# A change to a kernel

A Trainium2 kernel in raw Bass. Each change is traced through the code before it is run; then its result is given, and at the end why.

## The inputs

From the reference program:

~~~python
D_MODEL = 2048
BATCH = 1
SEQ = 1024
DEPTH = 1
CHUNK = 64
EPS = 1e-6
S5_WIDTH = D_MODEL // 2
S5_GROUP = 16
S5_GROUPS = S5_WIDTH // S5_GROUP
S5_STATE = 64
S5_DT_MIN = 1e-3
S5_DT_MAX = 1e-1
RET_HEADS = 8
RET_WIDTH = D_MODEL // 2
RET_V_HEAD = RET_WIDTH // RET_HEADS
RET_QK_HEAD = RET_V_HEAD // 2
RET_QK = RET_HEADS * RET_QK_HEAD
ROPE_BASE = 10000.0
COL_SIZES = (S5_WIDTH, S5_WIDTH, RET_QK, RET_QK, RET_WIDTH, RET_WIDTH, D_MODEL, D_MODEL)
IN_COLS = 2 * S5_WIDTH + 2 * RET_QK + 2 * RET_WIDTH + 2 * D_MODEL
SPLIT_IDX = (S5_WIDTH,
             2 * S5_WIDTH,
             2 * S5_WIDTH + RET_QK,
             2 * S5_WIDTH + 2 * RET_QK,
             2 * S5_WIDTH + 2 * RET_QK + RET_WIDTH,
             2 * S5_WIDTH + 2 * RET_QK + 2 * RET_WIDTH,
             2 * S5_WIDTH + 2 * RET_QK + 2 * RET_WIDTH + D_MODEL)
kernel_name = "hybrid_s5_retention_gated_block"
_drawn_inputs = setup_inputs
def setup_inputs(seed: int = 0) -> dict:
    key = jax.random.key(seed)
    ks = jax.random.split(key, 20)
    f32 = jnp.float32
    nrm = lambda k, s: jax.random.normal(k, s, f32)
    x = nrm(ks[0], (BATCH, SEQ, D_MODEL))
    norm_pre = 1.0 + 0.01 * nrm(ks[1], (DEPTH, D_MODEL))
    w_in = nrm(ks[2], (DEPTH, D_MODEL, IN_COLS)) * D_MODEL ** -0.5
    lam_re = -0.5 + 0.01 * nrm(ks[3], (DEPTH, S5_GROUPS, S5_STATE))
    lam_im = (math.pi * jnp.arange(S5_STATE, dtype=f32))[None, None, :] + 0.01 * nrm(ks[4], (DEPTH, S5_GROUPS, S5_STATE))
    log_step = jax.random.uniform(ks[5], (DEPTH, S5_GROUPS), f32, math.log(S5_DT_MIN), math.log(S5_DT_MAX))
    s5_b_re = nrm(ks[6], (DEPTH, S5_GROUPS, S5_STATE, S5_GROUP)) * (2 * S5_GROUP) ** -0.5
    s5_b_im = nrm(ks[7], (DEPTH, S5_GROUPS, S5_STATE, S5_GROUP)) * (2 * S5_GROUP) ** -0.5
    s5_c_re = nrm(ks[8], (DEPTH, S5_GROUPS, S5_GROUP, S5_STATE)) * (2 * S5_STATE) ** -0.5
    s5_c_im = nrm(ks[9], (DEPTH, S5_GROUPS, S5_GROUP, S5_STATE)) * (2 * S5_STATE) ** -0.5
    s5_d = nrm(ks[10], (DEPTH, S5_WIDTH))
    w_glu = nrm(ks[11], (DEPTH, S5_WIDTH, S5_WIDTH)) * S5_WIDTH ** -0.5
    b_glu = 0.01 * nrm(ks[12], (DEPTH, S5_WIDTH))
    w_proj_s5 = nrm(ks[13], (DEPTH, S5_WIDTH, D_MODEL)) * S5_WIDTH ** -0.5
    w_proj_ret = nrm(ks[14], (DEPTH, RET_WIDTH, D_MODEL)) * RET_WIDTH ** -0.5
    w_out = nrm(ks[15], (DEPTH, D_MODEL, D_MODEL)) * D_MODEL ** -0.5
    norm_post = 1.0 + 0.01 * nrm(ks[16], (DEPTH, D_MODEL))
    return {"x": x, "norm_pre": norm_pre, "w_in": w_in, "lam_re": lam_re, "lam_im": lam_im,
            "log_step": log_step, "s5_b_re": s5_b_re, "s5_b_im": s5_b_im, "s5_c_re": s5_c_re,
            "s5_c_im": s5_c_im, "s5_d": s5_d, "w_glu": w_glu, "b_glu": b_glu,
            "w_proj_s5": w_proj_s5, "w_proj_ret": w_proj_ret, "w_out": w_out, "norm_post": norm_post}
def setup_inputs(seed=0):
    import zlib
    import numpy as np
    out = dict(_drawn_inputs(seed))
    spreads = {}
    factors = {'norm_pre': 10.707,
     'lam_re': 64.0,
     'lam_im': 17.397,
     'log_step': 18.164,
     's5_b_re': 34.561,
     's5_b_im': 33.483,
     's5_c_re': 34.828,
     's5_c_im': 35.524,
     'b_glu': 28.37,
     'norm_post': 46.858}
    for name, (base, spread) in spreads.items():
        noise = np.random.default_rng([zlib.crc32(name.encode()), seed]).standard_normal(out[name].shape)
        drawn = base * np.exp(spread * noise) if base else spread * noise
        out[name] = __import__('jax').numpy.asarray(drawn.astype(out[name].dtype))
    for name, factor in factors.items():
        out[name] = (out[name] * factor).astype(out[name].dtype)
    return out
~~~

## The kernel

This version passes the check below. Parts that the changes do not touch are left out, as marked.

~~~python
import math
from contextlib import ExitStack
import numpy as np
import concourse.bass as bass
from concourse import mybir
F32 = mybir.dt.float32
F32R = mybir.dt.float32r
I32 = mybir.dt.int32
ALU = mybir.AluOpType
ACT = mybir.ActivationFunctionType
AX_X = mybir.AxisListType.X
P = 128
# ... lines 13 to 21 left out
QK_HEAD = V_HEAD // 2
ROPE_BASE = 10000.0
HALF = SEQ // 2
COLS = 512
# ... lines 26 to 28 left out
BLOCK = 128
# ... lines 30 to 33 left out
TILES = (8, 8, 8, 8, 8, 8, 8, 4, 8, 8, 4, 4, 4, 4, 8, 8)
BASE = tuple(7 * sum(TILES[:g]) for g in range(len(TILES) + 1))
# ... lines 36 to 38 left out
GU, GV, GZR, GZS, GGS0, GQK, GGS1, GGLU, GGR0, GGR1, GWS0, GWS1, GWR0, GWR1, GO0, GO1 = range(16)
ROWS_OUT = (GV, GO0, GO1)
ORDER = tuple((0, 5, 1, 2, 3, 4, 6) if g == GU else tuple(range(7)) for g in range(len(TILES)))
OP_BASE = {GU: 0, GO0: 56, GGLU: 112, GWS0: 140, GWR0: 168}
# ... lines 43 to 57 left out
def step_of(g, p, k):
    return BASE[g] + ORDER[g].index(p) * TILES[g] + k
def ended(s):
    if not 0 <= s < STEPS:
        return None
    g, p, k = place(s)
    return (g, p) if k == TILES[g] - 1 else None
# ... lines 65 to 77 left out
def a_loads(s):
    return (s - 7 * 8 * (1 if s < BASE[GO0] else 2)) // A_RING + 1
# ... lines 80 to 83 left out
    return k if TILES[g] == 8 else 4 + k
def bz_before(g):
    return sum(t // 4 for t in TILES[:g]) + (g > GU)
# ... lines 87 to 93 stand in the diff
    return dve_before(g) + dve_takes(g).index(p) + 1
def bx_count(g, k):
    return loads_until(g, k) + (k < 4)
GATE_AT = {GWS0: (20, 24, 30, 36), GWS1: (20, 24, 30, 36), GWR0: (20, 28, 32, 40), GWR1: (20, 23, 27, 31)}
ADD_AT = {GWS0: (20, 24, 30, 36), GWS1: (20, 24, 30, 36), GWR0: (24, 36, 38, 42), GWR1: (21, 24, 28, 32)}
GATE_STEP = {BASE[GWS0 + n // 4] + GATE_AT[GWS0 + n // 4][n % 4]: n for n in range(16)}
ADD_STEP = {BASE[GWS0 + n // 4] + ADD_AT[GWS0 + n // 4][n % 4]: n for n in range(16)}
def loads_until(g, k):
    return sum(t > k for t in TILES[:g + 1])
def build_program(nc, x, xT, wstream, gain_in, gain_out, b_glu, lam_re, lam_im, log_step,
                  b_ri, b_ir, c_ri, c_ir, d_rep, signs, eye, ones, dmat, zeta, xi,
                  gdec, rope, aops, spill, vrows, turned, m1d, m1p, m2d, m3d, out):
    with ExitStack() as ctx:
# ... lines 107 to 120 left out
        eye_sb = sb("eye_sb", [P, P])
        ones_sb = sb("ones_sb", [P, P])
# ... lines 123 to 131 left out
        rstd_out = sb("rstd_out", [P, 8])
# ... lines 133 to 137 left out
        psum = ctx.enter_context(nc.psum_tensor("psum", [P, 8, COLS], F32))
# ... lines 139 to 197 left out
        o_row = area(0, 16384).rearrange("p (i n) -> p i n", i=8)
        gain_row = area(16384, 2048)
        x_ring = area(18432, 4096).rearrange("p (s n) -> p s n", s=2)
        x_sum_rows = {0: x_ring[:, 0, :], 1: x_ring[:, 1, :], 4: by[:, 0:4, :].rearrange("p k m -> p (k m)"),
# ... lines 202 to 215 left out
        std_ready, rstd_ready = sem("std_ready"), sem("rstd_ready")
# ... lines 217 to 223 left out
        step_done = sem("step_done")
        act_evac, dve_evac, half_evac = sem("act_evac"), sem("dve_evac"), sem("half_evac")
# ... lines 226 to 261 left out
        out_squared, gained = sem("out_squared"), sem("gained")
        rows_normed, out_std = sem("rows_normed"), sem("out_std")
        rows_loaded = [sem(f"rows_loaded{n}") for n in range(2)]
        late_loaded = sem("late_loaded")
        rows_ready, out_stored = sem("rows_ready"), sem("out_stored")
        bank_done, row_scaled, row_added = sem("bank_done"), sem("row_scaled"), sem("row_added")
        block = ctx.enter_context(nc.Block())
        def half_row(n):
            return slice(D_MODEL // 2 * n, D_MODEL // 2 * (n + 1))
        def kept(b):
            return keep[:, b, :]
        def kept_4(b):
            return keep[:, b, :].rearrange("p (n m) -> p n m", n=4)
# ... lines 275 to 297 left out
        def main_banks(g):
            a = 4 * (g % 2)
            return psum[:, a:a + 4, :]
        def side_banks(g):
            a = 4 - 4 * (g % 2)
            return psum[:, a:a + 4, :]
# ... lines 304 to 326 left out
        def op_block(first, n=4):
# ... lines 328 to 333 left out
        def _(sp):
# ... lines 335 to 337 left out
            def load_x(q):
                i, first = q // 4, 4 * (q % 4)
# ... lines 340 to 346 left out
            def load_b11(g, k):
                if g:
                    last = TILES[g - 1] - 1
                    sp.wait_ge(split, 2 * (step_of(g - 1, 6, min(k, last)) + 1))
                sp.dma_start(bx[:, k, :], weights(g, 0, 0, k)).then_inc(bx_loaded[k], 16)
            def load_b12(g, k):
                if g:
                    last = TILES[g - 1] - 1
                    sp.wait_ge(split, 2 * (step_of(g - 1, 4, min(k, last)) + 1))
                sp.dma_start(by[:, k, :], weights(g, 0, 1, k)).then_inc(by_loaded[k], 16)
            def load_b22(g, k):
                if g == GU:
                    sp.wait_ge(split, 2 * (step_of(g, 5, k) + 1))
                else:
                    last = TILES[g - 1] - 1
                    sp.wait_ge(split, 2 * (step_of(g - 1, 6, min(k, last)) + 1))
                sp.dma_start(bz[:, k, :], weights(g, 1, 1, k)).then_inc(bz_loaded[k], 16)
            def load_b21(g, k):
                at = b21_slot(g, k)
                if g == GU:
                    sp.wait_ge(summed, sums_before(g, 4, k) + 1)
                    sp.wait_ge(split, 2 * (step_of(g, 3, k) + 1))
                elif TILES[g] == 8:
                    sp.wait_ge(split, 2 * (step_of(g, 4, k) + 1))
                else:
                    sp.wait_ge(split, 2 * (step_of(g - 1, 6, at if TILES[g - 1] == 8 else k) + 1))
                sp.dma_start(bz[:, at, :], weights(g, 1, 0, k)).then_inc(bz_loaded[at], 16)
            def store_ops(g, p):
                for n in range(2):
                    ks = slice(4 * n, 4 * n + 4)
                    whole = m_t if g == GO0 else h_t
                    if p in (A11, A12, A22):
                        i, first = (1, 8) if p == A22 else (0, 8 if p == A12 else 0)
                        src = whole[:, i, first + 4 * n:first + 4 * n + 4, :]
                        if g == GU:
                            sp.wait_ge(h_ready, h_order(i, first + 4 * n + 3) + 1)
# ... lines 383 to 457 left out
            def load_table(n):
                if n == 0:
                    sp.wait_ge(gz_ready, 4)
                dst, src = ((area(16384, 1024), dmat), (zeta_sb, zeta), (xi_sb, xi))[n]
                sp.dma_start(dst, src).then_inc(qkv_loaded, 16)
# ... lines 463 to 483 left out
            for s in range(STEPS):
# ... lines 485 to 577 left out
                    sp.dma_start(rope_last[:, 0:2], rope[1]).then_inc(rope_loaded, 16)
                if g == GGS1 and at == 17:
                    for b in range(4):
# ... lines 581 to 588 stand in the diff
                        sp.wait_ge(kept_stored[b], store_until(GQK, b))
                if g == GGR0 and 24 <= at < 54:
                    for n in range(32 * (at - 24) // 30, 32 * (at - 23) // 30):
                        load_qk(n)
                if g == GGR0 and 24 <= at < 56 and at % 4 == 0:
                    load_v((at - 24) // 4)
                if g == GGR1 and at in (16, 19, 22, 25):
# ... lines 596 to 602 left out
                    first = A21_RET if (i, c) == (1, 0) else OP_BASE[GWR0] + 4 * ((A11, A12), (A11, A22))[i][c]
                    sp.dma_start(y_r[:, i, c, :].rearrange("p (k m) -> p k m", k=4), op_block(first)).then_inc(yr_loaded, 16)
# ... lines 605 to 609 left out
                if g == GO0 and at == 44:
                    sp.wait_ge(op_stored[S4], 64)
                    sp.dma_start(gain_row, gain_out).then_inc(gain_row_loaded, 16)
                if g == GO1 and at == 8:
                    sp.wait_ge(op_stored[S4], 64)
                    for n in range(2):
                        sp.dma_start(x_sum_rows[n], x[n]).then_inc(rows_loaded[n], 16)
                if g == GO1 and at == 16:
                    sp.dma_start(out[2], x[2]).then_inc(late_loaded, 16)
                if g == GO1 and at in (44, 46):
                    n = at // 2 - 22
                    sp.wait_ge(split, 2 * (step_of(g, 4, TILES[g] - 1) + 1))
                    sp.wait_ge(rows_loaded[n], 48)
                    sp.dma_start(x_sum_rows[4 - n], x[4 - n]).then_inc(rows_loaded[n], 16)
                if g == GO1 and at == 48:
                    sp.wait_ge(gained, 4)
                    sp.wait_ge(out_squared, 16)
                    sp.wait_ge(rows_loaded[0], 64)
                    sp.dma_start(x_sum_rows[7], x[7]).then_inc(rows_loaded[0], 16)
                if g == GO1 and at in (53, 55):
                    n = (at - 43) // 2
                    sp.wait_ge(split, 2 * (step_of(g, 5, TILES[g] - 1) + 1))
# ... lines 632 to 640 stand in the diff
            for dst, src in ((ones_sb[:, :], ones), (sign_sb[:, :], signs), (d_sb, d_rep), (eye_sb[:, :], eye),
                             (bglu_sb[:, :], b_glu), (gdec_sb[:, :], gdec)):
                pool.dma_start(dst, src).then_inc(consts_loaded, 16)
# ... lines 644 to 753 left out
            pool.wait_ge(split, 2 * BASE[GV])
# ... lines 755 to 780 left out
            def load_zr(n):
                i, first = n // 4, BLOCK * (n % 4)
# ... lines 783 to 789 left out
            for n in range(BLOCKS):
                pool.wait_ge(z_scaled, 2 * n + 2)
                i, first = n // 4, BLOCK * (n % 4)
# ... lines 793 to 804 left out
            for n, row in enumerate((2, 2)):
                pool.wait_ge(row_scaled, n + 1)
# ... lines 807 to 810 left out
        def _(act):
            A = nc.scalar
# ... lines 813 to 815 left out
            def square_row(n):
                act.wait_ge((rows_loaded[0], rows_loaded[1], late_loaded, gain_row_loaded)[n % 4], 16 * (n // 4 + 1))
                A.activation(x_rows[n], x_rows[n], ACT.Square, accum_out=x_sum[:, n:n + 1]).then_inc(squared, 1)
            def root(i):
                act.wait_ge(squared, 8 - 4 * i)
                src = x_sum[:, 4 - 4 * i:8 - 4 * i]
                A.activation(x_rstd[:, i, :], src, ACT.Sqrt, scale=1.0 / D_MODEL, bias=eps_sb[:, 0:1]).then_inc(std_ready, 1)
            def take_norm(i):
                act.wait_ge(sums_done, 2 - i)
                A.activation(rstd[i], psum[:, 5 - 4 * i, :], ACT.Copy).then_inc(std_ready, 1)
                if i == 0:
                    A.activation(rstd_step, psum[:, 5, :].rearrange("p (c t) -> p t c", t=STEP), ACT.Copy).then_inc(std_ready, 1)
# ... lines 828 to 833 stand in the diff
            def heads(s):
                g, p, k = place(s)
                r = s % RING
                gain = 1.0
                if g == GU:
# ... lines 839 to 845 left out
                    elif p == A22:
# ... lines 847 to 856 left out
                if s >= RING:
                    act.wait_ge(step_done, s - RING + 1)
                A.activation(a_hi[:, r, :], left(s), ACT.Copy, scale=gain).then_inc(head, 1)
# ... lines 860 to 867 left out
                A.activation(b_hi[:, r, :], right(s), ACT.Copy).then_inc(head, 1)
            def free(b, g):
# ... lines 870 to 895 left out
                else:
                    act.wait_ge(gained, 4)
                    act.wait_ge(out_squared, 16)
            def take_first():
                act.wait_ge(step_done, step_of(GU, 0, TILES[GU] - 1) + 1)
                for n in range(4):
                    A.activation(by_step(kept(3))[:, n], token_as_step(product_banks(GU, 0))[:, n], ACT.Copy).then_inc(raw_taken, 1)
            def evacuate(g, p):
                act.wait_ge(step_done, step_of(g, p, TILES[g] - 1) + 1)
                b = {0: 0, 1: 1, 2: 2, 4: 3, 5: 0, 6: 3}[p]
                free(b, g)
                banks = product_banks(g, p)
                func = ACT.Copy
                if p == 6:
                    func = {GZR: ACT.Silu, GZS: ACT.Silu, GGS0: ACT.Sigmoid, GGS1: ACT.Sigmoid,
                            GGR0: ACT.Sigmoid, GGR1: ACT.Sigmoid}.get(g, ACT.Copy)
                if p == 6 and g == GGLU:
                    for n in range(4):
                        done = A.activation(kept_4(b)[:, n, :], banks[:, n, :], ACT.Sigmoid, bias=bglu_sb[:, n:n + 1])
                    done.then_inc(act_evac, 1)
                elif p == 6 and g in HALVES:
                    A.activation(kept_4(b)[:, 0:2], banks[:, 0:2], func).then_inc(half_evac, 1)
                    A.activation(kept_4(b)[:, 2:4], banks[:, 2:4], func).then_inc(act_evac, 1)
                else:
                    A.activation(kept_view(g, b), bank_view(g, banks), func).then_inc(act_evac, 1)
            def shape(g, p):
# ... lines 922 to 926 left out
                act.wait_ge(dve_evac, dve_count(g, p))
# ... lines 928 to 932 left out
                else:
                    A.activation(kept(b), kept(b), func).then_inc(shaped, 1)
            def shaped_until(g, p):
                return 3 * sum(i in (GZR, GZS, GGS0, GGS1, GGLU, GGR0, GGR1) for i in range(g)) + p - 2
            def store(g, p, parts=range(4)):
# ... lines 938 to 942 left out
                elif g in (GU, GV):
                    act.wait_ge(dve_evac, dve_count(g, p))
# ... lines 945 to 951 left out
                elif g == GV:
                    act.dma_start(vrows[4 * i:4 * i + 4, :, COLS * c:COLS * c + COLS].rearrange("n p m -> p n m"), kept_4(b)
                                  ).then_inc(kept_stored[b], 16)
                else:
                    act.dma_start(spilled(g, b), kept_4(b)).then_inc(kept_stored[b], 16)
            def squares(g, p, first=0, blocks=4):
# ... lines 958 to 963 stand in the diff
                    act.wait_ge(dve_evac, dve_count(g, p))
                for n in range(first, first + blocks):
# ... lines 966 to 972 stand in the diff
            m_junk = ret_state[:, :, :].rearrange("p a n -> p (a n)")
            def root_rows(i):
                act.wait_ge(rows_normed, 2 * i + 1)
                A.activation(rstd_out[:, ROWS_OF[i]], rstd_out[:, ROWS_OF[i]], ACT.Sqrt, scale=1.0 / D_MODEL,
                             bias=eps_sb[:, 0:1]).then_inc(out_std, 1)
            def scale_row(n, half):
                act.wait_ge(rows_normed, 2)
                act.wait_ge(gained, 7)
                A.activation(o_row[:, n, half_row(half)], o_row[:, n, half_row(half)], ACT.Copy, scale=rstd_out[:, n:n + 1]
                             ).then_inc(row_scaled, 1)
            def take_m2(bs):
                for b in bs:
                    j = b // 4
# ... lines 986 to 988 left out
                    A.activation(m2_stage[:, j % 4, 2 * (b % 4):2 * (b % 4) + 2, :], turned_bank(b)[:, :, 0:128], ACT.Copy
# ... lines 990 to 1008 left out
            def shift(j):
# ... lines 1010 to 1014 left out
                for par in range(2 if j < 2 else 1):
                    src = state[64 * par:64 * par + 64, 0:CHUNKS, 1, 4 * j:4 * j + 4].rearrange("p c k -> p k c")
                    A.activation(sc_ring[64:128, j % 2, par::2, :], src, ACT.Copy).then_inc(shifted_act, 1)
# ... lines 1018 to 1032 left out
            def retain():
                act.wait_ge(kept_stored[1], store_until(GGR0, 1))
                act.wait_ge(kept_stored[2], store_until(GGR0, 2))
                for n in range(BLOCKS):
                    o_n = o_t[n % 2]
                    for par in range(2):
# ... lines 1039 to 1041 left out
                        A.activation(o_n[:, par], psum[:, 4 + par, :].rearrange("p (a n) -> p a n", a=4), ACT.Copy
                                     ).then_inc(o_copied, 1)
                    for hd in range(HEADS):
                        act.wait_ge(o_copied, 2 * n + hd // 4 + 1)
                        A.activation(o_junk[:, 8 * (n % 2) + hd, :], o_n[:, hd // 4, hd % 4, :], ACT.Square,
# ... lines 1047 to 1051 left out
                    A.activation(o_rstd[:, n % 2, :], o_sum[:, n % 2, :], ACT.Sqrt, scale=1.0 / V_HEAD, bias=eps_sb[:, 0:1]
                                 ).then_inc(ostd_ready, 1)
                    act.wait_ge(o_inverse, n + 1)
# ... lines 1055 to 1060 stand in the diff
                if over in EARLY:
                    evacuate(*over)
                if over == (GV, 6):
# ... lines 1064 to 1066 left out
                if over == (GV, 6):
# ... lines 1068 to 1072 left out
                if s == 18:
                    evacuate(GU, 5)
# ... lines 1075 to 1080 left out
                over = ended(s - 3)
                if over and over[1] in ((1, 2, 4) if over[0] == GU else (0, 1, 2, 6)) and over != (GO1, 6) and over not in EARLY:
                    evacuate(*over)
                if over == (GZR, 6):
                    take_states()
                if over == (GQK, 6):
                    take_y()
# ... lines 1088 to 1095 stand in the diff
                    else:
                        shape(*over)
                over = (GU, 5) if s == 49 else ended(s - 6)
                if over and over[1] >= 3 and stored(over[0]) and over[0] != GQK and (over != (GU, 5) or s == 49) and over != (GU, 6):
                    store(*over)
                if BASE[GV] + 5 <= s < BASE[GV] + 13 and (s - BASE[GV] - 5) % 2 == 0:
                    store(GU, 6, [(s - BASE[GV] - 5) // 2])
                over = ended(s - 10)
                if over and 3 <= over[1] < 6 and over[0] == GQK:
                    store(*over)
                if s == BASE[GGS1] + 26:
                    store(GQK, 6)
                if BASE[GZS] <= s < BASE[GZS] + 56 and (s - BASE[GZS]) in range(18, 50, 4):
                    turn_m1((s - BASE[GZS] - 18) // 4)
                if s == BASE[GQK] + 55:
                    shift(0)
                if s == BASE[GGS1]:
# ... lines 1113 to 1119 stand in the diff
                if s == STEPS:
                    squares(GO1, 6, 0, 1)
                    squares(GO1, 6, 1, 1)
                    root_rows(1)
# ... lines 1124 to 1129 stand in the diff
            steps = [0]
            def then(ins):
                steps[0] += 1
# ... lines 1133 to 1221 left out
            def invert(i):
                n = 1 - i
                dve.wait_ge(std_ready, 2 * n + 1)
# ... lines 1225 to 1230 left out
            def scale_h(i, k):
                dve.wait_ge(std_ready, 4 - 2 * i)
# ... lines 1233 to 1236 left out
            def by_norm(b):
                norm = rstd_step.unsqueeze(1).broadcast_to([P, 4, STEP, HC])
                dve.wait_ge(std_ready, 5)
# ... lines 1240 to 1242 left out
                else:
                    dve.wait_ge(act_evac, 1)
                    V.tensor_tensor(by_step(kept(b)), by_step(kept(b)), norm, ALU.mult).then_inc(dve_evac, 1)
            def weights_summed(s):
# ... lines 1247 to 1249 left out
                if p == 1:
                    dve.wait_ge(by_loaded[k], 16 * loads_until(g, k))
                    dve.wait_ge(split, 2 * (step_of(g, 0, k) + 1))
                    V.tensor_tensor(bx[:, k, :], by[:, k, :], bx[:, k, :], ALU.subtract).then_inc(summed, 1)
                elif p == 2:
                    dve.wait_ge(bz_loaded[k], 16 * b22_count(g))
                    dve.wait_ge(split, 2 * (step_of(g, 1, k) + 1))
# ... lines 1257 to 1260 left out
                else:
                    at = b21_slot(g, k)
                    dve.wait_ge(bz_loaded[at], 16 * bz_before(g + 1))
                    dve.wait_ge(split, 2 * (step_of(g, 2, k) + 1))
# ... lines 1265 to 1277 left out
            def evacuate(g, p):
                dve.wait_ge(step_done, step_of(g, p, TILES[g] - 1) + 1)
                b = KEEP[p]
                dve.wait_ge(act_evac, 4 * g + (4 if g == GU and p == 4 else {3: 3, 4: 2, 5: 1, 6: 4}[p]))
                banks = product_banks(g, p)
                V.tensor_tensor(kept_view(g, b), bank_view(g, banks), kept_view(g, b), ALU.add).then_inc(dve_evac, 1)
# ... lines 1284 to 1318 left out
            def place_eye(r):
                V.tensor_copy(turner[:, r, :, 0:P], eye_sb[:, :].unsqueeze(1).broadcast_to([P, 8, P])).then_inc(turner_ready, 1)
            def place_outputs(j):
                V.tensor_copy(turner[:, j % 2, :, P:P + GROUP], cc_p[:, 8 * j:8 * j + 8, :]).then_inc(turner_ready, 1)
            def take_lags(bs):
                for b in bs:
                    j, first = b // 4, 2 * (b % 4)
# ... lines 1326 to 1394 left out
            def rotate(p, part):
# ... lines 1396 to 1400 left out
                if part == 0:
# ... lines 1402 to 1405 left out
                    else:
                        dve.wait_ge(rope_loaded, 32)
                        dve.wait_ge(kept_stored[3], store_until(GGS0, 3))
                        dve.wait_ge(dve_evac, dve_count(GQK, p))
# ... lines 1410 to 1465 left out
            def gate_o(n):
# ... lines 1467 to 1470 left out
                else:
                    dve.wait_ge(kept_stored[0], store_until(GGR0, 0))
# ... lines 1473 to 1487 left out
            def block_of_m(n):
                i, c = n % 2, (1, 1, 0, 0)[n % 4]
                first = 8 * (n // 4 % 2) + 4 * c
# ... lines 1491 to 1493 left out
            def gate_product(n):
# ... lines 1495 to 1499 left out
                else:
                    dve.wait_ge(dve_evac, dve_count(g, p))
                if g < GWR0:
                    if n == 0:
                        dve.wait_ge(yr_ops_stored, 4 * 16)
                    V.tensor_tensor(block_of_m(n), gates_of(n), kept_4(b), ALU.mult).then_inc(gated, 1)
                else:
                    V.tensor_tensor(gates_of(n), gates_of(n), kept_4(b), ALU.mult).then_inc(weighted, 1)
# ... lines 1508 to 1510 left out
                V.tensor_tensor(block_of_m(n), block_of_m(n), gates_of(n), ALU.add).then_inc(gated, 1)
            def take_rows(g, p):
# ... lines 1513 to 1519 stand in the diff
                if g == GO0 and p == 3:
# ... lines 1521 to 1527 stand in the diff
                dve.wait_ge(bank_done, n + 1)
                dve.wait_ge(out_squared, 28 + n + 1)
                V.tensor_tensor(o_row[:, 4 + n, col:col + COLS], main_banks(GO1)[:, n, :], gain_row[:, col:col + COLS],
                                ALU.mult).then_inc(gained, 1)
            def sum_rows(i):
                dve.wait_ge(out_squared, 28 + 2 * i)
                V.tensor_reduce(rstd_out[:, ROWS_OF[i]], ssq[:, ROWS_OF[i], :], AX_X, ALU.add).then_inc(rows_normed, 1)
            def invert_rows(i):
                dve.wait_ge(out_std, i + 1)
                V.reciprocal(rstd_out[:, ROWS_OF[i]], rstd_out[:, ROWS_OF[i]]).then_inc(rows_normed, 1)
            def finish_row(n, half):
                dve.wait_ge(rows_normed, 2 if n < 4 else 4 if n < 6 else 6)
                dve.wait_ge(gained, 7 if n < 4 else n + 4)
                if n in (5, 6):
                    dve.wait_ge(late_loaded, 16 * (n - 1))
                else:
                    dve.wait_ge(rows_loaded[int(n in (1, 3))], {0: 48, 1: 48, 3: 64, 4: 64, 7: 80}[n])
                cols = half_row(half)
                V.scalar_tensor_tensor(o_row[:, n, cols], o_row[:, n, cols], rstd_out[:, n:n + 1], x_sum_rows[n][:, cols],
                                       ALU.mult, ALU.add).then_inc(rows_ready, 1)
# ... lines 1548 to 1550 left out
            for s in range(STEPS + TAIL):
                if s < STEPS:
                    g, p, k = place(s)
                    at = s - BASE[g]
                else:
                    g, at = len(TILES), s - STEPS
                c = s - BASE[GZS] - 3
# ... lines 1558 to 1560 left out
                if s + RING < STEPS and not (place(s + RING)[1] == 6 and (TILES[place(s + RING)[0]] == 4 or place(s + RING)[0] == GO1)
                                             or place(s + RING)[:2] == (GU, 1)):
                    weights_summed(s + RING)
                if s < STEPS and TILES[g] == 4 and p == 4:
                    weights_summed(step_of(g, 6, k))
                if scanning:
                    scan_sum(c, 0)
                if s == BASE[GZR] + 2:
# ... lines 1569 to 1576 stand in the diff
                    weights_summed(step_of(g, 6, k))
                if scanning:
                    scan_sum(c, 1)
# ... lines 1580 to 1586 stand in the diff
                if over == (GQK, 6):
                    take_y()
                if over == (GGR0, 6):
                    retain()
                for part in range(3):
                    over = ended(s - 4 - part)
                    if over == (GQK, 5):
                        rotate(5, part)
                    over = ended(s - 4 - 2 * part)
                    if over in ((GQK, 3), (GQK, 4)):
                        rotate(over[1], part)
                    if s == BASE[GGS1] + 17 + 3 * part:
                        rotate(6, part)
                over = ended(s - 7)
                if over and over[0] == GGLU and over[1] >= 3:
                    finish_glu(over[1])
                over = ended(s - 5)
                if s in GATE_STEP:
                    gate_product(GATE_STEP[s])
                if s in ADD_STEP and ADD_STEP[s] >= 8:
# ... lines 1607 to 1622 stand in the diff
                    for k in T1_AT.get(at, ()):
                        weights_summed(step_of(GU, 1, k))
                    if at in (12, 20):
                        invert(at == 12)
                    for k in S1_AT.get(at, ()):
# ... lines 1628 to 1693 left out
                if g == GGR0 and at == 55:
# ... lines 1695 to 1698 left out
                if g == GGR1:
# ... lines 1700 to 1702 left out
                        dve.wait_ge(yr_loaded, 4 * 16)
                    if at in (37, 39, 41, 44):
                        if at == 44:
# ... lines 1706 to 1712 stand in the diff
                    finish_row(3, 1)
                    invert_rows(1)
                    finish_row(4, 0)
                    gain_bank(2)
                    gain_bank(3)
# ... lines 1718 to 1724 stand in the diff
        def _(pe):
            T = nc.tensor
            def spread_norm(i):
# ... lines 1728 to 1732 left out
                T.matmul(psum[:, 5 - 4 * i, :], ones_sb[:, :], rstd[i], start=True, stop=True).then_inc(sums_done, 1)
            def banks_free(g, p):
                if g == GV and p < 2:
                    pe.wait_ge(dve_evac, dve_count(GU, 6 if p else 4))
                    pe.wait_ge(act_evac, 4)
                elif p == 0 and g:
                    pe.wait_ge(dve_evac, dve_before(g))
# ... lines 1740 to 1742 left out
                elif g == GU and p in (1, 2):
                    pe.wait_ge(std_ready, 2 if p == 1 else 6)
                elif p == 1:
# ... lines 1746 to 1749 left out
                            pe.wait_ge(state_ready, 28)
                            pe.wait_ge(k_zeta_ready, 7)
                elif p in (2, 3, 4):
# ... lines 1753 to 1758 stand in the diff
                if g == GZR and p == 0:
                    pe.wait_ge(lags_taken, 28)
                if g == GZR and p == 1:
# ... lines 1762 to 1770 left out
            def multiply(s):
                g, p, k = place(s)
                r = s % RING
                if k == 0:
# ... lines 1775 to 1783 stand in the diff
                    else:
                        pe.wait_ge(split, 2 * s + part)
                    a = a_lo if part == 1 else a_hi
                    b = b_lo if part == 2 else b_hi
                    for n in range(4):
# ... lines 1789 to 1792 left out
                        if g in ROWS_OUT:
                            done = T.matmul(bank, a[:, r, cols], b[:, r, :], start=first and part == 0, stop=last and part == 2,
                                            skip_group_check=on)
                        else:
                            done = T.matmul(bank, b[:, r, cols], a[:, r, :], start=first and part == 0, stop=last and part == 2,
                                            skip_group_check=on)
                done.then_inc(step_done, 1)
            def multiply_last():
                for n in range(4):
                    cols = slice(P * n, P * n + P)
                    for s in (STEPS - 2, STEPS - 1):
                        r = s % RING
                        for part in range(3):
# ... lines 1806 to 1809 left out
                            a = a_lo if part == 1 else a_hi
                            b = b_lo if part == 2 else b_hi
# ... lines 1812 to 1817 stand in the diff
                for b in range(32):
                    j = b // 4
# ... lines 1820 to 1827 left out
                    for a in range(2):
                        w = window[:, 2 * b + a].rearrange("p i h -> p (i h)")
                        done = T.matmul(turned_bank(b)[:, a, :], w, turner[:, j % 2, 2 * (b % 4) + a, :], start=True, stop=True)
                    done.then_inc(m2_full, 1)
            def step_inputs():
                pe.wait_ge(dve_evac, dve_before(GZS))
# ... lines 1834 to 1849 left out
            def outputs():
                pe.wait_ge(dve_evac, dve_before(GGS1))
# ... lines 1852 to 1937 left out
            for s in range(STEPS):
# ... lines 1939 to 1942 left out
                if s == BASE[GGS1]:
                    outputs()
                if s == BASE[GGR0] + 53:
                    pe.wait_ge(dve_evac, dve_before(GGR1))
# ... lines 1947 to 1949 left out
                if s == BASE[GGR1]:
                    retain()
                if s == BASE[GGR1] + 3:
                    turn_o(BLOCKS - 1)
                if s < STEPS - 2:
# ... lines 1955 to 1960 stand in the diff
    log_g = np.log1p(-np.exp2(-5.0 - np.arange(HEADS)))
    idx = np.arange(BLOCK)
    scale = QK_HEAD ** -0.5
    ahead = (idx[:, None] // CHUNK) > (idx[None, :] // CHUNK)
    dist = np.abs(idx[None, :] - idx[:, None])
    dmat = np.where(ahead, 0.0, np.exp(dist[None] * log_g[:, None, None])) * scale
    dmat = dmat.reshape(4, 2, BLOCK, BLOCK).transpose(2, 1, 0, 3).reshape(BLOCK, -1)
    zeta = np.exp((BLOCK - 1 - idx)[:, None] * log_g[None, :]) * scale
# ... lines 1969 to 1971 left out
    gdec = np.repeat(np.exp(BLOCK * log_g).reshape(4, 2).T, QK_HEAD, axis=0)
    return [np.ascontiguousarray(a, dtype=np.float32) for a in (dmat, zeta, xi, gdec)]
def rope_table():
    half = QK_HEAD // 2
    inv = np.float32(ROPE_BASE) ** (-np.arange(0, QK_HEAD, 2, dtype=np.float32) / np.float32(QK_HEAD))
    angle = (np.arange(SEQ, dtype=np.float32)[None, :] * inv.astype(np.float32)[:, None]).astype(np.float32)
    both = np.stack([np.cos(angle.astype(np.float64)), np.sin(angle.astype(np.float64))], 1)
    both = np.tile(both, (P // half, 1, 1)).reshape(P, 2, 2, HALF).transpose(2, 0, 1, 3)
    return np.ascontiguousarray(both, dtype=np.float32)
# ... lines 1981 to 1986 left out
    at = np.cumsum([0, S5_WIDTH, S5_WIDTH, 512, 512, S5_WIDTH, S5_WIDTH, D_MODEL, D_MODEL])
# ... lines 1988 to 2000 left out
        both = np.concatenate([a.transpose(1, 0, 2), b.transpose(1, 0, 2)], axis=0)
# ... lines 2002 to 2045 left out
~~~

## The check

Each version is built for the chip and then run in the instruction-level simulator with its race detector on. The run must end, and the outputs must be finite and agree with the reference within bounds. A version can fail by a data race, a semaphore race, a deadlock, NaN or inf, wrong values, a read of memory that it has not written, or a refusal by the build. The simulator fills memory that was never written with NaN and refuses most reads of bytes that still belong to an earlier tile.

## Change 1, to the kernel above

~~~diff
--- before.py
+++ after.py
@@ -87,7 +87,7 @@
 def b22_count(g):
     return 2 if g == GU else bz_before(g) + 1
 def dve_takes(g):
-    return [3, 5, 4, 6] if g == GU else [3, 4, 5]
+    return {GU: [3, 5, 4, 6], GO1: [3, 4]}.get(g, [3, 4, 5])
 def dve_before(g):
     return sum(len(dve_takes(i)) for i in range(g))
 def dve_count(g, p):
@@ -581,8 +581,8 @@
                         sp.wait_ge(kept_stored[b], store_until(GZS, b))
                 if g == GGS1 and at in (17, 20, 38, 42):
                     load_zs((17, 20, 38, 42).index(at))
-                if g == GGR0 and at in (2, 4, 6):
-                    load_table(at // 2 - 1)
+                if g == GGR0 and at in (18, 20, 22):
+                    load_table((at - 18) // 2)
                 if g == GGR0 and at == 24:
                     sp.wait_ge(ys_stored, 7 * 16)
                     for b in range(4):
@@ -632,9 +632,12 @@
                     sp.wait_ge(summed, sums_before(g, 6, TILES[g] - 1) + 1)
                     sp.wait_ge(late_loaded, 16 * (n - 2))
                     sp.dma_start(x_sum_rows[n], x[n]).then_inc(late_loaded, 16)
-            for n, piece in enumerate((0, 0, 1, 1, 3, 3, 4, 4, 5, 5, 6, 6, 7, 7)):
+            for n, piece in enumerate((0, 0, 1, 1, 3, 3, 4, 4, 5, 5, 6, 6)):
                 sp.wait_ge(rows_ready, n + 1)
                 sp.dma_start(out[piece][:, half_row(n % 2)], o_row[:, piece, half_row(n % 2)]).then_inc(out_stored, 16)
+            for half in range(2):
+                sp.wait_ge(row_scaled, 4 + half)
+                sp.dma_start(out[7][:, half_row(half)], o_row[:, 7, half_row(half)]).then_inc(out_stored, 16)
             sp.wait_ge(out_stored, 14 * 16)
         @block.gpsimd
         def _(pool):
@@ -828,6 +831,9 @@
             def give_back():
                 act.wait_ge(first_scaled, 1)
                 A.activation(token_as_step(product_banks(GU, 2)), by_step(kept(3)), ACT.Copy).then_inc(std_ready, 1)
+            def give_back_last():
+                act.wait_ge(dve_evac, dve_count(GO1, 3))
+                A.activation(side_banks(GO1), kept_4(0), ACT.Copy).then_inc(std_ready, 1)
             act.wait_ge(setup_step, 1)
             A.activation(rstd[1][:, 0:1], eps_sb[:, 0:1], ACT.Sqrt)
             act.wait_ge(gain_loaded, 16)
@@ -958,6 +964,8 @@
                 b = KEEP[p]
                 if (g, p) == (GO1, 6):
                     act.wait_ge(bank_done, first + 1)
+                elif (g, p) == (GO1, 5):
+                    act.wait_ge(step_done, step_of(GO1, 5, 7) + 1)
                 elif p == 6:
                     act.wait_ge(act_evac, 4 * g + 4)
                 else:
@@ -966,7 +974,10 @@
                     count = 16 * (g - GO0) + 4 * (p - 3) + n
                     if count:
                         act.wait_ge(out_squared, count)
-                    block_n = main_banks(g)[:, n, :] if (g, p) == (GO1, 6) else kept_4(b)[:, n, :]
+                    if g == GO1 and p >= 5:
+                        block_n = (main_banks(g) if p == 6 else side_banks(g))[:, n, :]
+                    else:
+                        block_n = kept_4(b)[:, n, :]
                     A.activation(m_junk, block_n, ACT.Square,
                                  accum_out=ssq[:, 4 * HALF_OF[b] + n, 2 * (g - GO0) + COL_OF[b]:2 * (g - GO0) + COL_OF[b] + 1]
                                  ).then_inc(out_squared, 1)
@@ -1055,6 +1066,13 @@
                     for a in range(4):
                         last = A.activation(o_n[:, 0, a, :], o_n[:, 0, a, :], ACT.Copy, scale=o_rstd[:, n % 2, a:a + 1])
                     last.then_inc(o_scaled_act, 1)
+            def finish_last():
+                act.wait_ge(rows_normed, 6)
+                A.activation(ones_sb[:, :], eye_sb[:, :], ACT.Copy, scale=rstd_out[:, 7:8]).then_inc(row_scaled, 1)
+                for half in range(2):
+                    act.wait_ge(bank_done, 6 + 2 * half)
+                    A.activation(o_row[:, 7, half_row(half)].rearrange("p (n m) -> p n m", n=2),
+                                 side_banks(GO1)[:, 2 * half:2 * half + 2, :], ACT.Copy).then_inc(row_scaled, 1)
             ROW_AT = (8, 9, 11, 12, 17, 18, 19, 20)
             for s in range(STEPS + TAIL):
                 over = ended(s - 3)
@@ -1088,8 +1106,10 @@
                 if over == (GGR0, 6):
                     retain()
                 over = ended(s - 5)
-                if ended(s - 3) == (GO1, 5) or ended(s - 4) == (GO1, 5):
-                    squares(GO1, 5, 2 * (s - BASE[GO1] - 50), 2)
+                if s == BASE[GO1] + 37:
+                    give_back_last()
+                if s in (BASE[GO1] + 49, BASE[GO1] + 50):
+                    squares(GO1, 5, 2 * (s - BASE[GO1] - 49), 2)
                 elif over and over[1] >= 3 and over not in ((GO1, 5), (GO1, 6)):
                     if over[0] in (GO0, GO1):
                         squares(*over)
@@ -1113,7 +1133,7 @@
                     shift(1)
                 if s == BASE[GO1] + 36:
                     A.activation(x_rstd[:, 0, 0:1], eps_sb[:, 0:1], ACT.Sqrt)
-                if s == BASE[GO1] + 53:
+                if s == BASE[GO1] + 52:
                     root_rows(0)
                     scale_row(2, 0)
                     scale_row(2, 1)
@@ -1124,6 +1144,7 @@
                     squares(GO1, 6, 2, 1)
                     squares(GO1, 6, 3, 1)
                     root_rows(2)
+                    finish_last()
         @block.vector
         def _(dve):
             V = nc.vector
@@ -1513,7 +1534,9 @@
                 b = KEEP[p]
                 i = HALF_OF[b]
                 col = COLS * (2 * (g - GO0) + COL_OF[b])
-                if p == 6:
+                if (g, p) == (GO1, 5):
+                    dve.wait_ge(step_done, step_of(GO1, 5, 7) + 1)
+                elif p == 6:
                     dve.wait_ge(act_evac, 4 * g + 4)
                 else:
                     dve.wait_ge(dve_evac, dve_count(g, p))
@@ -1521,7 +1544,7 @@
                     dve.wait_ge(gain_row_loaded, 48)
                     for op in (A11, S4, S3, A12, A22):
                         dve.wait_ge(op_stored[op], 64)
-                V.tensor_tensor(o_row[:, 4 * i:4 * i + 4, col:col + COLS], kept_4(b),
+                V.tensor_tensor(o_row[:, 4 * i:4 * i + 4, col:col + COLS], side_banks(GO1) if (g, p) == (GO1, 5) else kept_4(b),
                                 gain_row[:, col:col + COLS].unsqueeze(1).broadcast_to([P, 4, COLS]), ALU.mult).then_inc(gained, 1)
             def gain_bank(n):
                 col = COLS * (2 + COL_OF[KEEP[6]])
@@ -1569,8 +1592,6 @@
                     take_lags(range(16))
                 if s == BASE[GGR1] + 2:
                     decay_scores(1)
-                if ended(s - 3) == (GO1, 5):
-                    evacuate(GO1, 5)
                 if s < STEPS:
                     rests(s)
                 if s < STEPS and g == GO1 and p == 5:
@@ -1580,7 +1601,7 @@
                 over = ended(s - 3)
                 if over == (GV, 6):
                     take_lags(range(16, 32))
-                if over and over[1] in dve_takes(over[0]) and over not in ((GU, 5), (GO1, 5)):
+                if over and over[1] in dve_takes(over[0]) and over != (GU, 5):
                     evacuate(*over)
                 if over == (GZR, 6):
                     take_states()
@@ -1607,16 +1628,15 @@
                     add_to_m(ADD_STEP[s])
                 if over and over[0] == GO1 and 3 <= over[1] < 5:
                     take_rows(*over)
+                if g == GO1 and at == 49:
+                    take_rows(GO1, 5)
                 if g == GO1 and at == 50:
-                    take_rows(GO1, 5)
+                    sum_rows(0)
                 if g == GO1 and at == 51:
-                    sum_rows(0)
-                if g == GO1 and at == 52:
                     invert_rows(0)
                     finish_row(0, 0)
-                    finish_row(0, 1)
-                if g == GO1 and at in (53, 55):
-                    finish_row(1, (at - 53) // 2)
+                if g == GO1 and 52 <= at < 56:
+                    finish_row((0, 1, 1, 3)[at - 52], (1, 0, 1, 0)[at - 52])
                 if g == GO1 and 1 <= at < 5:
                     take_rows(GO0, at + 2)
                 if g == GU:
@@ -1706,7 +1726,6 @@
                             dve.wait_ge(yr_summed, 1)
                         sum_y(y_r, s_ret, yr_loaded, yr_summed, (37, 39, 41, 44).index(at))
                 if s == STEPS:
-                    finish_row(3, 0)
                     gain_bank(0)
                     gain_bank(1)
                     sum_rows(1)
@@ -1718,7 +1737,7 @@
                     sum_rows(2)
                     finish_row(4, 1)
                     invert_rows(2)
-                    for n in (5, 6, 7):
+                    for n in (5, 6):
                         finish_row(n, 0)
                         finish_row(n, 1)
         @block.tensor
@@ -1753,6 +1772,8 @@
                     pe.wait_ge(act_evac, 4 * g + p - 1)
                 elif g == GU and p == 6:
                     pe.wait_ge(dve_evac, dve_count(g, 3))
+                elif (g, p) == (GO1, 5):
+                    pe.wait_ge(std_ready, 7)
                 elif p in (5, 6) and g != GU:
                     pe.wait_ge(dve_evac, dve_count(g, p - 2))
             def between_done(g, p):
@@ -1775,9 +1796,9 @@
                     banks_free(g, p)
                     between_done(g, p)
                 banks = product_banks(g, p)
-                first = k == 0 and (p in (0, 1) or p == 5 and g != GU or (g, p) == (GU, 6))
+                first = k == 0 and (p in (0, 1) or p == 5 and g not in (GU, GO1) or (g, p) == (GU, 6))
                 last = k == TILES[g] - 1
-                on = p in (2, 3, 4) or p == 6 and g != GU or p == 5 and g == GU
+                on = p in (2, 3, 4) or p == 6 and g != GU or p == 5 and g in (GU, GO1)
                 for part in range(3):
                     if part == 0:
                         pe.wait_ge(head, 2 * s + 2)
@@ -1812,6 +1833,17 @@
                             done = T.matmul(main_banks(GO1)[:, n, :], a[:, r, cols], b[:, r, :], start=False,
                                             stop=s == STEPS - 1 and part == 2, skip_group_check=True)
                     done.then_inc(bank_done, 1)
+            def add_last():
+                pe.wait_ge(gained, 7)
+                pe.wait_ge(out_squared, 28)
+                pe.wait_ge(rows_loaded[0], 80)
+                for n in range(4):
+                    T.matmul(side_banks(GO1)[:, n, :], eye_sb[:, :], x_sum_rows[7][:, COLS * n:COLS * n + COLS], start=True, stop=False)
+                pe.wait_ge(row_scaled, 3)
+                pe.wait_ge(gained, 11)
+                for n in range(4):
+                    T.matmul(side_banks(GO1)[:, n, :], ones_sb[:, :], o_row[:, 7, COLS * n:COLS * n + COLS], start=False, stop=True
+                             ).then_inc(bank_done, 1)
             def turn_windows():
                 pe.wait_ge(dve_evac, dve_before(GZR))
                 pe.wait_ge(window_ready, 8)
@@ -1955,6 +1987,7 @@
                     multiply(s)
                 elif s == STEPS - 2:
                     multiply_last()
+                    add_last()
                 if s in (11, 19):
                     spread_norm(s == 11)
 def retention_tables():
~~~

### Trace

1. The hunks, in order.
   - `dve_takes`: GO1 loses p=5.
   - `load_table`: moves from steps 2, 4, 6 to 18, 20, 22 of GGR0.
   - Stores: 12 waits on `rows_ready`, plus row 7 on `row_scaled` 4 and 5.
   - `give_back_last`: ACT copies `kept_4(0)` into `side_banks(GO1)`, then increments `std_ready`.
   - `squares`: for (GO1,5) reads `side_banks`, gated on `step_done`.
   - `finish_last`: writes `ones_sb`, then `o_row[7]` from PSUM.
   - ACT schedule: give-back at 37, squares at 49 and 50, `root_rows(0)` at 52.
   - DVE: `take_rows(GO1,5)` at 49 reads `side_banks`; no evacuation of p=5; `finish_row` calls move, and row 7 is dropped.
   - PE: p=5 waits `std_ready` 7 and accumulates with `start=False`; `add_last` is new.

2. Evacuation counts. `dve_before` sums only earlier groups, and GO1 is the last, so no earlier count moves. `dve_count(GO1,3)` and `dve_count(GO1,4)` are unchanged. The other waits on p=5's count, in `squares` and `take_rows`, are replaced by `step_done`. No printed caller asks for `dve_count(GO1,5)`.

3. Tables. `(at - 18) // 2` gives 0, 1, 2. All three are still queued before `load_qk` at 24, so the order of `qkv_loaded` increments from these two calls is unchanged. The gate `gz_ready` 4 remains. The left-out uses of the area cannot be judged.

4. `std_ready`. `root` gives 2, `take_norm` gives 2 plus 1 for `rstd_step`, and `give_back` gives 1: total 6, which agrees with the PE wait of 6 at (GU,2). The new increment makes 7, matching the p=5 wait.

5. Are the given-back bytes and banks ready? DVE evacuation of p=3 waits `act_evac` 4g+3, which covers ACT's p=0 write to keep 0, and `step_done` of p=3. ACT waits `dve_count(GO1,3)`, so both facts reach it. The old p=5 wait used `dve_count(g, p - 2)`, which ties p=5's banks to p=3's. Those are the side banks, since p=6 uses main. ACT at 37 therefore writes after the last read, and PE waits 7 before step 40.

6. Would a matmul with `start=False` add onto the ACT data? The Trainium skill's PSUM page says that ACT writes leave `has_written` alone and matmuls without the first flag add where it is set. The p=1/p=3 matmuls covered all 512 columns of these banks, and nothing printed clears them before p=5. The addition replaces the former DVE add of p=5 onto keep 0. The values agree.

7. Schedule at 37. p=3 ends at step 31 and DVE evacuates it in iteration 34. ACT's wait at 37 needs nothing it issues later. At 49, step 47 must be complete; its heads and rests belong to earlier iterations. DVE at 51 waits `out_std` 1 while ACT reaches `root_rows(0)` at 52; formerly the pair was 52 and 53, the same distance. No cycle appears.

8. Readers of the side banks after p=5. ACT in iteration 49 does `act.wait_ge(step_done, step_of(GO1, 5, 7) + 1)`, then squares `side_banks(GO1)[:, n, :]` for n=0, 1. Iteration 50 does n=2, 3. Its only other wait is `out_squared` 24+n, which is ACT's own chain. DVE in iteration 49 does the same `step_done` wait, then one `V.tensor_tensor` reads all of `side_banks(GO1)`. With GO1 = 15, `side_banks` is `a = 4 - 4`, banks 0 to 3, all 128 partitions.

9. Does anything order those two engines? Following DVE's wait: `step_done` of step 47, set by PE. Following ACT's: the same event. DVE does not wait for `out_squared` 25 to 28 before `take_rows`; `sum_rows(0)` waits 28 only in iteration 50, after the read. ACT does not wait for `gained` 7 before squaring. Thus both start at one PE event: ACT squares bank 0 while DVE streams from bank 0, and DVE crosses banks 1 to 3 while ACT squares them.

10. Is read beside read harmless? The PSUM page counts ScalarE read with VectorE read on one bank and quadrant as a collision, returning wrong data. The p=6 code orders this same pair: `gain_bank` waits `out_squared` 28+n+1 before reading main bank n, although the square writes only `m_junk` and `ssq`. The p=5 reads previously came from keep 0 in SBUF, where two readers need no order. Moving them to PSUM brought no such wait, so the conflict stands.

11. `add_last`. `gained` 7 (4 from GO0, 3 from GO1) and `out_squared` 28 finish both side-bank readers before PE overwrites. `rows_loaded[0]` reaches 80 with x[7] in place. `gained` 11 is reached by `gain_bank(3)`. `row_scaled` is 2 after row 2, then 3 for the scaled identity. ACT waits `rows_normed` 6, which is `invert_rows(2)`.

12. Row 7 output. `bank_done` is 4 after `multiply_last`, then 5 to 8. ACT waits 6 and copies banks 0 and 1, then 8 and copies 2 and 3, while PE is at most in the other pair. Columns 0 to 1023 of `o_row[7]` are overwritten only after both matmuls that read them. The stores wait 4 and 5; the total is 12+2 = 14 increments of 16. The diagonal product gives rstd times row 7 plus x, the former formula.

13. `rows_ready` order. Iterations 51 to 55 produce (0,0), (0,1), (1,0), (1,1), (3,0), then the tail gives (3,1), rows 4, 5 and 6: twelve, in the store order. `finish_row(3,0)` waits `rows_loaded[1]` 64, which SP supplies at 46.

14. Weighing. The give-back, the counts and the last-row path close. The unordered ACT and DVE reads of PSUM banks 0 to 3 after step 47 do not close, and both are released by the same increment. The forecast is a PSUM bank conflict there. The residual doubt is whether the detector reports two reads; the `out_squared` wait in `gain_bank` suggests that it does.

Verdict before the run: it fails with a data race (chance of passing: 17 in 100).

### Result

The version failed with a data race.

~~~text
PsumBankConflict: PSUM bank conflict (core 0): Activation READ(psum) and the earlier DVE READ(psum) both use PSUM bank 0, partitions 0-31, and nothing orders them: the earlier instruction is DVE instruction #2894 and engine Activation is only synchronized with DVE instructions through #2888.
Prior Instruction I-13739 : DVE TensorTensor wait:S[step_done]>=748 out=[dt.float32@work_set+1024:[[23200, 128], [2048, 4], [1, 512]]] in=[dt.float32@psum_set:[[4096, 128], [1, 2048]], dt.float32@work_set+17408:[[23200, 128], [0, 4], [1, 512]]] op=AluOpType.mult  update:S[gained]++1
Current Instruction I-7554 : ACT Activation wait:S[out_squared]>=24 out=[dt.float32@ret_state_set:[[512, 128], [1, 512]], dt.float32@ssq_set+2:[[32, 128], [1, 1]]] in=[dt.float32@psum_set:[[4096, 128], [1, 512]], 0, 1, 0] func=ActivationFunctionType.Square  update:S[out_squared]++1
~~~

## Trying a fix

Step 9 found this fault. DVE #2894, waiting only on `step_done` 748, is `take_rows(GO1, 5)`; the ACT Square, waiting on `out_squared` 24, is the first p=5 square. They meet in bank 0. The DVE read needs a wait for all four squares, `out_squared` 28.

~~~diff
--- before.py
+++ after.py
@@ -1537,4 +1537,5 @@
                 if (g, p) == (GO1, 5):
                     dve.wait_ge(step_done, step_of(GO1, 5, 7) + 1)
+                    dve.wait_ge(out_squared, 28)
                 elif p == 6:
                     dve.wait_ge(act_evac, 4 * g + 4)
~~~

Count 28 follows the fourth square, so the one DVE read of banks 0 to 3 comes after every ACT read. DVE has already run `rests(49)` and all sums for p=6, so ACT likely reaches its squares of iteration 50 without DVE; left-out schedule lines leave some deadlock doubt. Increment 29 is chained after 28 on ACT. The main remaining risk is a hidden fault in `add_last` or in left-out users of the moved table or of `x_sum_rows[7]`. Chance of passing: 83 in 100.

The patched version passed the check.

The run confirms that waiting for all four squares orders the two readers and brings no deadlock or wrong value in the simulator; the patched version was not run on a chip. The patch cures the fault. The rule asks only for an order between the two readers, in either direction; the try wrote that the DVE read needs the wait, but that is one of the two directions. Since one `tensor_tensor` reads banks 0 to 3, DVE gives up working on one bank while ACT squares another. The kept `step_done` wait in `take_rows` is now implied by `out_squared` 28. The printed lines show no other place to mend.

## Why change 1 failed

The deciding rule is in the Trainium skill's PSUM page and in the message: two engines on one bank and quadrant need an order, even read beside read. Before the change, a DVE evacuation put the p=5 sums into keep 0 in SBUF, and both readers took them there, where two reads need no order.

A chip is exposed too: the PSUM page measured ScalarE read against VectorE read as `PSUM_COLLISION`, with wrong data. Here one PE increment releases both. Their overlap on a chip is not run.

The trace in hindsight. The forecast was right, by the real cause. Steps 8 to 10 decided it, and they hold. Step 14's doubt, whether two reads are reported, is settled by the message. The patched version keeps the give-back, the `start=False` accumulation, the row 7 path and the moved table loads, so the simulator found no fault in what steps 3, 6, 11, 12 and 13 cover. Step 3 leaned on left-out lines for the area's other uses, and steps 5 and 6 for `product_banks`.

To carry over. When a change makes two engines read a result directly in PSUM instead of from an SBUF copy, check that, wherever the two touch the same bank and quadrant, one engine's access is ordered after the other's, by a direct wait or a chain of waits; a shared wait on the producing matmul does not order the two readers.
